# A change to a kernel

A Trainium2 kernel in Tile for eight cores. Each change is traced through the code before it is run; then its result is given, and at the end why.

## The inputs

From the reference program:

~~~python
D_MODEL = 1024
BATCH = 1
SEQ = 1024
DEPTH = 1
DEC_BATCH = 1
DEC_SEQ = 256
PAST_LEN = 128
GLA_HEADS = 4
GLA_DK = 64
GLA_DV = 128
GLA_GATE_RANK = 16
GLA_GATE_NORMALIZER = 16.0
GLA_CHUNK = 64
FNET_GROUPS = 4
FNET_GROUP_DIM = 128
PEER_HEADS = 8
PEER_NKEYS = 128
PEER_EXPERTS = PEER_NKEYS * PEER_NKEYS
PEER_QDIM = 256
PEER_TOPK = 16
PEER_TOKEN_BLOCK = 128
PLE_DIM = 256
LN_EPS = 1e-5
RMS_EPS = 1e-6
DEEPNORM_ALPHA = (2.0 * DEPTH) ** 0.25
DEEPNORM_BETA = (8.0 * DEPTH) ** -0.25
QK_WIDTH = GLA_HEADS * GLA_DK
V_WIDTH = GLA_HEADS * GLA_DV
F_WIDTH = FNET_GROUPS * FNET_GROUP_DIM
OFF_Q = 0
OFF_K = OFF_Q + QK_WIDTH
OFF_V = OFF_K + QK_WIDTH
OFF_R = OFF_V + V_WIDTH
OFF_AF = OFF_R + V_WIDTH
OFF_AB = OFF_AF + GLA_GATE_RANK
OFF_F = OFF_AB + GLA_GATE_RANK
IN_COLS = OFF_F + F_WIDTH
kernel_name = 'hybrid_gla_fnet_peer_encoder'
_drawn_inputs = setup_float32
def setup_float32(seed: int = 0) -> dict:
    key = jax.random.key(0)
    ks = jax.random.split(key, 27)
    f32 = jnp.float32
    nrm = lambda k, shape, scale: jax.random.normal(k, shape, f32) * scale
    d = D_MODEL
    return {
        'x_prompt': nrm(ks[0], (BATCH, SEQ, d), 1.0),
        'x_sample': nrm(ks[1], (DEC_BATCH, DEC_SEQ, d), 1.0),
        'p_prompt': nrm(ks[2], (DEPTH, BATCH, SEQ, PLE_DIM), 1.0),
        'p_sample': nrm(ks[3], (DEPTH, DEC_BATCH, DEC_SEQ, PLE_DIM), 1.0),
        'w_in': nrm(ks[4], (DEPTH, d, IN_COLS), d ** -0.5),
        'w_af2': nrm(ks[5], (DEPTH, GLA_GATE_RANK, QK_WIDTH), GLA_GATE_RANK ** -0.5),
        'b_af': nrm(ks[6], (DEPTH, QK_WIDTH), 0.1),
        'w_ab2': nrm(ks[7], (DEPTH, GLA_GATE_RANK, QK_WIDTH), GLA_GATE_RANK ** -0.5),
        'b_ab': nrm(ks[8], (DEPTH, QK_WIDTH), 0.1),
        'gla_norm_g': 1.0 + nrm(ks[9], (DEPTH, GLA_DV), 0.02),
        'w_ao': nrm(ks[10], (DEPTH, V_WIDTH, d), V_WIDTH ** -0.5),
        'w_fo': nrm(ks[11], (DEPTH, F_WIDTH, d), F_WIDTH ** -0.5),
        'w_mg': nrm(ks[12], (DEPTH, d, 2 * d), d ** -0.5),
        'b_mg': nrm(ks[13], (DEPTH, 2 * d), 0.02),
        'w_o': nrm(ks[14], (DEPTH, d, d), DEEPNORM_BETA * d ** -0.5),
        'ln1_g': 1.0 + nrm(ks[15], (DEPTH, d), 0.02),
        'ln1_b': nrm(ks[16], (DEPTH, d), 0.02),
        'w_pq': nrm(ks[17], (DEPTH, d, PEER_HEADS * PEER_QDIM), d ** -0.5),
        'peer_keys': nrm(ks[18], (DEPTH, PEER_HEADS, 2, PEER_NKEYS, PEER_QDIM // 2), (PEER_QDIM // 2) ** -0.5),
        'peer_u': nrm(ks[19], (DEPTH, PEER_EXPERTS, d), d ** -0.5),
        'peer_v': nrm(ks[20], (DEPTH, PEER_EXPERTS, d), DEEPNORM_BETA),
        'w_pg': nrm(ks[21], (DEPTH, d, d), d ** -0.5),
        'w_pe': nrm(ks[22], (DEPTH, PLE_DIM, d), DEEPNORM_BETA * PLE_DIM ** -0.5),
        'ln2_g': 1.0 + nrm(ks[23], (DEPTH, d), 0.02),
        'ln2_b': nrm(ks[24], (DEPTH, d), 0.02),
    }
def setup_float32(seed=0):
    import zlib
    import numpy as np
    out = dict(_drawn_inputs(seed))
    spreads = {}
    factors = {'b_af': 3.037,
     'b_ab': 3.08,
     'gla_norm_g': 3.555,
     'b_mg': 4.754,
     'ln2_g': 2.903,
     'ln2_b': 2.849}
    for name, (base, spread) in spreads.items():
        noise = np.random.default_rng([zlib.crc32(name.encode()), seed]).standard_normal(out[name].shape)
        drawn = base * np.exp(spread * noise) if base else spread * noise
        out[name] = jnp.asarray(drawn.astype(out[name].dtype))
    for name, factor in factors.items():
        out[name] = (out[name] * factor).astype(out[name].dtype)
    return out
def setup_inputs():
    return {k: jnp.asarray(v).astype(jnp.bfloat16) for k, v in setup_float32(0).items()}
~~~

## The kernel

This version passes the check below. Parts that the changes do not touch are left out, as marked.

~~~python
import numpy as np
import ml_dtypes
import concourse.bass as bass
from concourse import mybir
from concourse.kernels.custom_comms.mesh import (
    tile_mesh_allgather_device,
    tile_mesh_alltoall_device,
    tile_mesh_einops_device,
    tile_mesh_reducescatter_device,
)
BF = mybir.dt.bfloat16
F32 = mybir.dt.float32
I32 = mybir.dt.int32
ACT = mybir.ActivationFunctionType
OP = mybir.AluOpType
AX = mybir.AxisListType
ALPHA = 2.0 ** 0.25
GROUPS = [list(range(8))]
OFF_Q, OFF_K, OFF_V, OFF_R, OFF_A, OFF_F = 0, 256, 512, 1024, 1536, 1568
SEGS = [(0, 1, 16, 0), (1, 1, 8, 16), (2, 1, 5, 24), (3, 1, 4, 29), (4, 1, 3, 33), (5, 3, 2, 36), (8, 8, 1, 42)]
NC_ = 50
WARM = 32
def input_shard_spec():
    c = ("core_a", "core_b", "hbm")
    return {"peer_u": (None, c, None), "peer_v": (None, c, None)}
def _consts():
    bf = ml_dtypes.bfloat16
# ... lines 28 to 40 left out
    def dft(n, half):
        k = np.arange(n)
        out = []
        for d in range(2):
            tt = np.arange(half) if d == 0 else n - 1 - np.arange(half)
            a = 2 * np.pi * ((np.outer(tt, k)) % n) / n
            if n == 1024:
                m = np.concatenate([np.cos(a[:, 0:512]), -np.sin(a[:, 0:512]), np.cos(a[:, 512:514])], 1) / np.sqrt(n)
            else:
                m = np.concatenate([np.cos(a), -np.sin(a)], 1) / np.sqrt(n)
            out.append(m)
        return np.stack(out)
    return (c2.astype(bf), cst.astype(bf), dft(1024, 512).astype(bf), dft(256, 128).astype(bf))
def kernel(tc, ins, outs):
    nc = tc.nc
    V, S, G, T, SY = nc.vector, nc.scalar, nc.gpsimd, nc.tensor, nc.sync
# ... lines 57 to 61 left out
    ds_d = nc.inline_tensor(dsn, "k_ds")
    pid = nc.partition_id()
    hd = pid // 2
    dr = pid % 2
    DS = bass.ds
    from contextlib import ExitStack
    es = ExitStack()
    pool = es.enter_context(tc.tile_pool(name="pers", bufs=1))
    arena = es.enter_context(tc.tile_pool(name="arena", bufs=1))
    psp = es.enter_context(tc.psum_pool(name="ps", bufs=8))
    ET = mybir.EngineType
    es.enter_context(tc.manual_schedule(engines={ET.PE, ET.SP, ET.Activation}))
    KB = 1024
    def ps(shape=None, dt=F32):
        return psp.tile(shape or [128, 512], dt, tag="ps", name="ps")
    def sb(p, shape, dt, name):
        return p.tile(shape, dt, name=name, tag=name)
    def nbytes(shape, dt):
        n = 1
        for d_ in shape[1:]:
            n *= d_
        return n * mybir.dt.size(dt)
    def at(off, shape, dt, name, bufs=1):
        return arena.tile(shape, dt, name=name, tag=name, bufs=bufs, offset=int(off * KB))
    class Bump:
        def __init__(self, lo, hi):
            self.cur, self.hi = int(lo * KB), int(hi * KB)
        def __call__(self, shape, dt, name, bufs=1):
            n = (nbytes(shape, dt) + 31) // 32 * 32
            t = arena.tile(shape, dt, name=name, tag=name, bufs=bufs, offset=self.cur)
            self.cur += n * bufs
            assert self.cur <= self.hi, (name, self.cur, self.hi)
            return t
    c2 = sb(pool, [128, 256], BF, "c2")
    cst = sb(pool, [128, 768], BF, "cst")
# ... lines 97 to 99 left out
    def x_load(b):
        xb = at(58, [128, 1024], BF, "xb", bufs=10)
        if b < 8:
            src = ins["x_prompt"][0, DS(dr * ((7 - 2 * b) * 128) + b * 128, 128), :]
        else:
            src = ins["x_sample"][0, DS(dr * ((1 - 2 * (b - 8)) * 128) + (b - 8) * 128, 128), :]
        SY.dma_start(out=xb[:], in_=src)
        return xb
    xbs = [x_load(0)]
    SY.dma_start(out=c2[:], in_=c2_d[DS(dr, 1), :, :].rearrange("o p f -> (o p) f"))
    dm_n = np.zeros((2, 128, 2), np.float32)
    for d in range(2):
# ... lines 112 to 116 left out
    permd, mask = c2[:, 0:128], c2[:, 128:256]
    ident, rev, dftd, iota = cst[:, 0:128], cst[:, 128:256], cst[:, 256:512], cst[:, 512:640]
    b4_sb = cst[:, 640:768]
    identf = sb(pool, [128, 128], F32, "identf")
# ... lines 121 to 126 left out
    G.memset(epsr[:], 1e-6)
    epsl = sb(pool, [128, 1], F32, "epsl")
    G.memset(epsl[:], 1e-5 / (ALPHA * ALPHA))
    esc = sb(pool, [128, 1], F32, "esc")
    G.memset(esc[0:64, :], 1.0 / 16)
    G.memset(esc[64:128, :], -1.0 / 16)
    stg = sb(pool, [21, 128], BF, "stg")
    col = sb(pool, [128, 21], F32, "col")
    hbmg = sb(pool, [128, 2], F32, "hbmg")
    hglag = sb(pool, [128, 1], F32, "hglag")
    nbias = sb(pool, [128, 1], F32, "nbias")
    def column_params():
        stp = ps([128, 64], BF)
        T.transpose(stp[:, 0:21], stg[:, :], ident[0:21, 0:21])
        V.tensor_copy(out=col[:], in_=stp[:, 0:21])
        V.tensor_scalar_mul(hbmg[:], col[:, 0:2], 0.5)
        V.tensor_scalar_mul(hglag[:], col[:, 18:19], 0.5)
        V.tensor_sub(nbias[:], col[:, 19:20], col[:, 20:21])
        V.scalar_tensor_tensor(out=nbias[:], in0=nbias[:], scalar=dmk[:, 1:2], in1=col[:, 19:20], op0=OP.mult, op1=OP.subtract)
    rab = Bump(114, 143)
    xTo = rab([128, 8, 160], BF, "xTo")
    xaP = rab([128, 1024], BF, "xaP")
    xaS = rab([32, 1024], BF, "xaS")
    orP = rab([128, 8, 128], BF, "orP")
    orS = rab([32, 8, 128], BF, "orS")
    fr = rab([128, 8, 160], BF, "fr")
    osP = rab([128, 8, 128], BF, "osP")
    osS = rab([32, 8, 128], BF, "osS")
    fs = rab([128, 8, 160], BF, "fs")
    rab.cur += 4096
    kb = at(107, [128, 16, 128], BF, "kb")
    keysT = rab([128, 16, 128], BF, "keysT")
    pT = rab([128, 2, 160], BF, "pT")
    ppP = at(47, [128, 256], BF, "ppP")
    ppS = at(47.5, [32, 256], BF, "ppS")
    cp_rr = [0]
    def evac(out, in_):
        cp_rr[0] ^= 1
        if cp_rr[0]:
            V.tensor_copy(out=out, in_=in_)
        else:
            S.copy(out=out, in_=in_)
    ra = Bump(187, 202)
    xT = at(143, [128, 8, 1280], BF, "xT")
    wr = ins["w_in"][0, :, :].rearrange("(k p) c -> p k c", p=128)
    wqk = ra([128, 8, 128], BF, "wqk")
    wva = ra([128, 8, 160], BF, "wva")
    wf = ra([128, 8, 128], BF, "wf")
    wg2 = ra([128, 128], BF, "wg2")
    dfs = ra([128, 512], BF, "dfs")
    vt = ra([128, 10, 128], BF, "vt")
    ktok = ra([128, 10, 64], BF, "ktok")
    r54 = Bump(74, 88.5)
    fT = r54([128, 640], BF, "fT")
    Y = r54([128, 5, 256], BF, "Y")
    aT = r54([128, 1280], BF, "aT")
    wmgc = r54([128, 8, 256], BF, "wmgc")
    dfp = at(98, [128, 4, 1026], BF, "dfp")
    rs32 = Bump(32, 47)
    sp = rs32([128, 1280], F32, "sp")
    Ef = rs32([128, 1280], F32, "Ef")
    B = rs32([128, 10, 128], F32, "B")
    Bf = B[:].rearrange("p c t -> p (c t)")
    GRP = ((0, 512), (512, 512), (1024, 256))
    G.dma_start(out=wg2[0:16, 0:64], in_=ins["w_af2"][0, :, DS(hd * 64, 64)])
    G.dma_start(out=wg2[16:32, 0:64], in_=ins["w_ab2"][0, :, DS(hd * 64, 64)])
    G.dma_start(out=stg[19:20, 0:64], in_=ins["b_af"][:, DS(hd * 64, 64)])
    G.dma_start(out=stg[20:21, 0:64], in_=ins["b_ab"][:, DS(hd * 64, 64)])
    G.dma_start(out=stg[19:20, 64:128], in_=ins["b_af"][:, DS(hd * 64, 64)])
    G.dma_start(out=stg[20:21, 64:128], in_=ins["b_ab"][:, DS(hd * 64, 64)])
    S.dma_start(out=stg[2:10, :], in_=ins["ln1_g"][0, :].rearrange("(k p) -> k p", p=128))
    S.dma_start(out=stg[10:18, :], in_=ins["ln1_b"][0, :].rearrange("(k p) -> k p", p=128))
    S.dma_start(out=stg[18:19, :], in_=ins["gla_norm_g"][:, :])
    G.dma_start(out=stg[0:2, :], in_=ins["b_mg"][0, DS(pid * 256, 256)].rearrange("(k p) -> k p", p=128))
    def va_block(b):
        p = ps()
        for k in range(8):
            mm(p[:, 0:128], xT[:, k, b * 128:(b + 1) * 128], wva[:, k, 0:128], start=(k == 0), stop=(k == 7))
        S.copy(out=vt[:, b, :], in_=p[:, 0:128])
    def gate_rank(g):
        c0, n = GRP[g]
        p = ps()
        for k in range(8):
            q = k % 4
            mm(p[32 * q:32 * q + 32, 0:n], wva[:, k, 128:160], xT[:, k, c0:c0 + n], start=(k < 4), stop=(k > 3), tile_position=(0, 32 * q))
        V.tensor_scalar_mul(aT[:, c0:c0 + n], p[:, 0:n], dmk[:, 0:1])
    def gate_group(g):
        c0, n = GRP[g]
        p = ps()
        mm(p[:, 0:n], wg2[:], aT[:, c0:c0 + n], start=True, stop=True)
        S.activation(out=sp[:, c0:c0 + n], in_=p[:, 0:n], func=ACT.Softplus, scale=-1.0, bias=nbias[:])
    def gate_scan(g):
        c0, n = GRP[g]
        V.tensor_tensor_scan(out=Bf[:, c0:c0 + n], data0=ones[:].to_broadcast([128, n]), data1=sp[:, c0:c0 + n],
                             initial=(Bf[:, c0 - 1:c0] if g == 1 else 0.0), op0=OP.mult, op1=OP.add)
        b0, nb = c0 // 128, n // 128
        (V if g == 2 else G).tensor_tensor(out=Ef[:, c0:c0 + n].rearrange("p (c t) -> p c t", c=nb), in0=B[:, b0:b0 + nb, 63:64].to_broadcast([128, nb, 128]),
                        in1=B[:, b0:b0 + nb, :], op=OP.subtract)
    qkp = []
    def qk_mm(g):
        c0, n = GRP[g]
        p = ps()
        for k in range(8):
            mm(p[:, 0:n], wqk[:, k, :], xT[:, k, c0:c0 + n], start=(k == 0), stop=(k == 7))
        qkp.append(p)
    SY.dma_start(out=wva[:, :, 0:128], in_=wr[:, :, DS(hd * 128 + OFF_V, 128)])
    warm0 = sb(pool, [128, 1], F32, "warm0")
    S.activation(out=warm0[:], in_=wrm[:, 0:1], func=ACT.Softplus)
# ... lines 235 to 239 left out
    for b in range(10):
        if b:
            xbs.append(x_load(b))
        xb = xbs[b]
        if b == 2:
            SY.dma_start(out=wva[:, :, 128:160], in_=wr[:, :, OFF_A:OFF_A + 32])
            SY.dma_start(out=dmk[:], in_=dm_d[DS(dr, 1), :, :].rearrange("o p f -> (o p) f"))
        if b == 3:
            SY.dma_start(out=cst[:], in_=cst_d[:, :])
        if b == 6:
            SY.dma_start(out=wqk[:, :, 0:64], in_=wr[:, :, DS(hd * 64 + OFF_Q, 64)])
            SY.dma_start(out=wqk[:, :, 64:128], in_=wr[:, :, DS(hd * 64 + OFF_K, 64)])
        pt = ps([128, 8, 128], BF)
        for k in range(8):
            T.transpose(pt[:, k, :], xb[:, k * 128:(k + 1) * 128], permd)
        (S.copy if b in (1, 3, 5, 8) else V.tensor_copy)(out=xT[:, :, b * 128:(b + 1) * 128], in_=pt[:])
        if 0 < b < 4:
            va_block(b - 1)
        elif b > 4:
            va_block(b - 2)
        if b == 4:
            V.tensor_copy(out=identf[:], in_=ident)
            V.tensor_copy(out=iotai[:], in_=iota)
            column_params()
            gate_rank(0)
            V.tensor_copy(out=wg2[0:32, 64:128], in_=wg2[0:32, 0:64])
            for q in range(1, 4):
                V.tensor_copy(out=wg2[32 * q:32 * q + 32, :], in_=wg2[0:32, :])
        if b == 8:
            gate_rank(1)
    gate_rank(2)
    gate_group(0)
    gate_scan(0)
    gate_group(1)
    va_block(8)
    gate_group(2)
    for g in (1, 2):
        gate_scan(g)
    va_block(9)
    for g in range(3):
        qk_mm(g)
    order_a.close()
    SY.dma_start(out=wf[:], in_=wr[:, :, DS(hd * 128 + OFF_F, 128)])
    SY.dma_start(out=dfp[:], in_=dp_d[DS(dr, 1), :, :].rearrange("o (b p) f -> p (o b) f", p=128))
    SY.dma_start(out=dfs[:], in_=ds_d[DS(dr, 1), :, :].rearrange("o p f -> (o p) f"))
    SY.dma_start(out=xaP[:], in_=ins["x_prompt"][0, DS(pid * 128, 128), :])
    SY.dma_start(out=xaS[:], in_=ins["x_sample"][0, DS(pid * 32, 32), :])
    def u_load(b):
        ub = at(163, [128, 1024], BF, "ub2", bufs=5) if 10 <= b < 15 else at(48, [128, 1024], BF, "ub", bufs=5)
        SY.dma_start(out=ub[:], in_=ins["peer_u"][0, b * 128:(b + 1) * 128, :])
        return ub
    ubs = [u_load(b) for b in range(5)]
    SY.dma_start(out=kb[:], in_=ins["peer_keys"][0].rearrange("h p k c -> (h p k) c").rearrange("(q i) c -> q i c", i=16))
    SY.dma_start(out=ppP[:], in_=ins["p_prompt"][0, 0, DS(pid * 128, 128), :])
    SY.dma_start(out=ppS[:], in_=ins["p_sample"][0, 0, DS(pid * 32, 32), :])
    SY.dma_start(out=wmgc[:], in_=ins["w_mg"][0, :, DS(pid * 256, 256)].rearrange("(k p) c -> p k c", p=128))
    wrr = at(58, [128, 8, 512], BF, "wrr")
    SY.dma_start(out=wrr[:], in_=ins["w_in"][0, :, OFF_R:OFF_R + 512].rearrange("(k p) c -> p k c", p=128))
    wfo = at(66, [128, 4, 1024], BF, "wfo")
    SY.dma_start(out=wfo[:], in_=ins["w_fo"][0, :, :].rearrange("(k p) c -> p k c", p=128))
    wao = at(90, [128, 4, 1024], BF, "wao")
    SY.dma_start(out=wao[:], in_=ins["w_ao"][0, :, :].rearrange("(k p) c -> p k c", p=128))
    uT = at(0, [128, 8, 2048], BF, "uT")
    def u_tr(b, ub):
        p = ps([128, 8, 128], BF)
        for k in range(8):
            T.transpose(p[:, k, :], ub[:, k * 128:(k + 1) * 128], ident)
        return p
    def u_transpose(b, ub, e):
        u_evac(b, u_tr(b, ub), e)
    def u_evac(b, p, e):
        if e:
            V.tensor_copy(out=uT[:, :, b * 128:(b + 1) * 128], in_=p[:])
        else:
            S.copy(out=uT[:, :, b * 128:(b + 1) * 128], in_=p[:])
    for (c0, n) in GRP:
        S.activation(out=Ef[:, c0:c0 + n], in_=Ef[:, c0:c0 + n], func=ACT.Exp, scale=esc[:])
    gam = sb(pool, [64, 10], F32, "gam")
    V.tensor_sub(gam[:, 0:9], B[0:64, 0:9, 63], B[0:64, 1:10, 63])
    S.activation(out=gam[:, 0:9], in_=gam[:, 0:9], func=ACT.Exp, scale=1.0 / 16)
    rx = Bump(163, 171)
    fp = [ps(), ps()]
    for (c0, n, p) in ((0, 512, fp[0]), (1024, 128, fp[1])):
        for k in range(8):
            mm(p[:, 0:n], wf[:, k, :], xT[:, k, c0:c0 + n], start=(k == 0), stop=(k == 7))
    qk = rx([128, 1280], BF, "qk")
    k0 = rx([64, 1280], BF, "k0")
    for g in range(3):
        c0, n = GRP[g]
        p = qkp[g]
        V.tensor_mul(qk[:, c0:c0 + n], p[:, 0:n], Ef[:, c0:c0 + n])
        S.copy(out=k0[:, c0:c0 + n], in_=qk[64:128, c0:c0 + n])
    rd = Bump(171, 187)
    sc = rd([128, 10, 128], BF, "sc")
    Tb = rd([64, 10, 128], BF, "Tb")
    Vs = rd([64, 10, 128], F32, "Vs")
    for (b0, nb) in ((0, 4), (4, 4), (8, 2)):
        p = ps([128, 4, 64], BF)
        for c in range(nb):
            T.transpose(p[:, c, :], k0[:, (b0 + c) * 128:(b0 + c + 1) * 128], ident[0:64, 0:64])
        S.copy(out=ktok[:, b0:b0 + nb, :], in_=p[:, 0:nb, :])
        p = ps()
        for c in range(nb):
            cc = b0 + c
            mm(p[:, c * 128:(c + 1) * 128], k0[:, cc * 128:(cc + 1) * 128], qk[0:64, cc * 128:(cc + 1) * 128], start=True, stop=True)
        V.scalar_tensor_tensor(out=sc[:, b0:b0 + nb, :], in0=p[:, 0:nb * 128].rearrange("p (c t) -> p c t", c=nb), scalar=3.0e38,
                               in1=mask.unsqueeze(1).to_broadcast([128, nb, 128]), op0=OP.min, op1=OP.mult)
    for (b0, cl) in ((0, range(0, 4)), (4, range(4, 7)), (8, range(8, 9))):
        p = ps()
# ... lines 349 to 351 left out
        for c in cl:
            j = c - b0
            if c in (0, 8):
                V.tensor_copy(out=Vs[:, c, :], in_=p[0:64, j * 128:(j + 1) * 128])
            else:
                V.scalar_tensor_tensor(out=Vs[:, c, :], in0=Vs[:, c - 1, :], scalar=gam[:, c - 1:c], in1=p[0:64, j * 128:(j + 1) * 128],
                                       op0=OP.mult, op1=OP.add)
# ... lines 359 to 361 left out
    for b in range(5):
        p = ps()
        mm(p[:, 0:256], fT[:, b * 128:(b + 1) * 128], dftd, start=True, stop=True)
        S.copy(out=Y[:, b, :], in_=p[:, 0:256])
    pc, pn = ps(), ps()
    pn1 = ps([128, 2], F32)
    for b in range(4):
        mm(pc[:], Y[:, b, 0:128], dfp[:, b, 0:512], start=(b == 0), stop=(b == 3))
        mm(pn1[:], Y[:, b, 0:128], dfp[:, b, 1024:1026], start=(b == 0), stop=(b == 3))
    for b in range(4):
        mm(pn[:], Y[:, b, 128:256], dfp[:, b, 512:1024], start=(b == 0), stop=(b == 3))
    dcs = r54([128, 512], F32, "dcs")
    S.copy(out=dcs[:], in_=pc[:])
    dns = r54([128, 512], F32, "dns")
    S.copy(out=dns[:], in_=pn[:])
    V.tensor_add(fs[:, 0:4, 0:128], dcs[:].rearrange("p (s t) -> p s t", s=4), dns[:].rearrange("p (s t) -> p s t", s=4))
    for s_ in range(5, 8):
        hi = 1024 - 128 * s_
        G.tensor_sub(fs[:, s_, 0:128], dcs[:, hi:hi - 128:-1], dns[:, hi:hi - 128:-1])
    G.tensor_sub(fs[:, 4, 1:128], dcs[:, 511:384:-1], dns[:, 511:384:-1])
    V.tensor_copy(out=fs[:, 4, 0:1], in_=pn1[:, 0:1])
    p = ps()
    for cs in range(2):
        mm(p[:, 0:256], Y[:, 4, cs * 128:(cs + 1) * 128], dfs[:, cs * 256:(cs + 1) * 256], start=(cs == 0), stop=(cs == 1))
    evac(fs[:, :, 128:160], p[:, 0:256].rearrange("p (s t) -> p s t", s=8))
    tile_mesh_alltoall_device(tc, fr[:], fs[:], replica_groups=GROUPS)
    wo = at(98, [128, 8, 1024], BF, "wo")
    SY.dma_start(out=wo[:], in_=ins["w_o"][0, :, :].rearrange("(k p) c -> p k c", p=128))
    keys_v = keysT[:].rearrange("c g (k i) -> c i g k", i=16)
    def keys_transpose(q):
        p = ps([128, 8, 128], BF)
        for k in range(8):
            T.transpose(p[:, k, :], kb[:, 8 * q + k, :], ident)
        for k in range(8):
            (V.tensor_copy if k % 2 else S.copy)(out=keys_v[:, 8 * q + k, :, :], in_=p[:, k, :].rearrange("c (g k) -> c g k", k=8))
    def p_transpose():
        p = ps([128, 2, 160], BF)
        for k in range(2):
            T.transpose(p[:, k, 0:128], ppP[:, k * 128:(k + 1) * 128], ident)
        for k in range(2):
            T.transpose(p[:, k, 128:160], ppS[:, k * 128:(k + 1) * 128], ident[0:32, 0:32])
        S.copy(out=pT[:], in_=p[:])
    def x_transpose(q):
        p = ps([128, 4, 160], BF)
        for k in range(4):
            kk = 4 * q + k
            T.transpose(p[:, k, 0:128], xaP[:, kk * 128:(kk + 1) * 128], ident)
        for k in range(4):
            kk = 4 * q + k
            T.transpose(p[:, k, 128:160], xaS[:, kk * 128:(kk + 1) * 128], ident[0:32, 0:32])
        S.copy(out=xTo[:, 4 * q:4 * q + 4, :], in_=p[:])
    for c0 in (0, 4):
        po = [ps() for _ in range(4)]
        for c in range(c0, c0 + 4):
            mm(po[c - c0][:, 0:128], sc[:, c, :], vt[:, c, :], start=True, stop=(c == 0))
        for c in range(max(c0, 1), c0 + 4):
            mm(po[c - c0][:, 0:128], qk[0:64, c * 128:(c + 1) * 128], Tb[:, c, :], start=False, stop=True)
        for c in range(c0, c0 + 4):
            V.tensor_copy(out=osP[:, DS(dr * (7 - 2 * c) + c, 1), :], in_=po[c - c0][:, 0:128].unsqueeze(1))
        if c0 == 0:
            for c in range(4):
                u_transpose(c, ubs[c], c % 2)
    tile_mesh_alltoall_device(tc, orP[:], osP[:], replica_groups=GROUPS)
    u_transpose(4, ubs[4], 0)
    for q in range(2):
        x_transpose(q)
    keys_transpose(0)
    for c in (8, 9):
        po = [ps() for _ in range(4)]
        for u in range(4):
            mm(po[u][0:32, 0:128], sc[:, c, u * 32:u * 32 + 32], vt[:, c, :], start=True, stop=(c == 8))
        if c == 9:
            for u in range(4):
                mm(po[u][0:32, 0:128], qk[0:64, c * 128 + u * 32:c * 128 + u * 32 + 32], Tb[:, 9, :], start=False, stop=True)
        for u in range(4):
            t = 4 * (c - 8) + u
            V.tensor_copy(out=osS[:, DS(dr * (7 - 2 * t) + t, 1), :], in_=po[u][0:32, 0:128].unsqueeze(1))
    tile_mesh_alltoall_device(tc, orS[:], osS[:], replica_groups=GROUPS)
    keys_transpose(1)
    p_transpose()
    rh = Bump(32, 47)
    hT = rh([128, 8, 160], BF, "hT")
    zT = rh([128, 8, 160], F32, "zT")
    ubs += [u_load(b) for b in range(5, 10)]
    rb = Bump(173, 202)
    M3 = ((0, 3), (3, 3), (6, 2))
    order_b = ExitStack()
    order_b.enter_context(tc.manual_schedule(engines={ET.DVE}))
    rg = Bump(163, 173)
    gst = rg([128, 2, 1280], BF, "gst")
    gsd = rg([128, 8, 2, 160], BF, "gsd")
    for (c0, n) in GRP:
        for m in range(2):
            p = ps()
            for k in range(8):
                mm(p[:, 0:n], wmgc[:, k, m * 128:(m + 1) * 128], xT[:, k, c0:c0 + n], start=(k == 0), stop=(k == 7))
            S.activation(out=gst[:, m, c0:c0 + n], in_=p[:, 0:n], func=ACT.Tanh, scale=0.5, bias=hbmg[:, m:m + 1])
        if c0 < 1024:
            for b in range(c0 // 128, (c0 + n) // 128):
                V.tensor_copy(out=gsd[:, DS(dr * (7 - 2 * b) + b, 1), :, 0:128], in_=gst[:, :, b * 128:(b + 1) * 128].unsqueeze(1))
        else:
            for u in range(8):
                V.tensor_copy(out=gsd[:, DS(dr * (7 - 2 * u) + u, 1), :, 128:160], in_=gst[:, :, 1024 + u * 32:1056 + u * 32].unsqueeze(1))
    rx2 = Bump(143, 163)
    gr2 = rx2([128, 8, 2, 160], BF, "gr2")
    tile_mesh_alltoall_device(tc, gr2[:].rearrange("p r j t -> p r (j t)"), gsd[:].rearrange("p r j t -> p r (j t)"), replica_groups=GROUPS)
    wpq = []
    for q in range(4):
        wpq.append(at(58 + 8 * q, [128, 8, 512], BF, f"wpq{q}"))
    for q in (2,):
        SY.dma_start(out=wpq[q][:], in_=ins["w_pq"][0, :, q * 512:(q + 1) * 512].rearrange("(k p) c -> p k c", p=128))
    ubs += [u_load(b) for b in range(10, 15)]
    frs = rb([128, 4, 160], BF, "frs")
    V.tensor_add(frs[:], fr[:, 0::2, :], fr[:, 1::2, :])
    warm = sb(pool, [128, 1], F32, "warm")
    S.activation(out=warm[:], in_=ones[:], func=ACT.Ln)
    aoT = rb([128, 4, 160], BF, "aoT")
    osq, ot, rr, op_ = [], [], [], []
    for q in range(2):
        p = ps([128, 2, 160], F32)
        for j in range(2):
            h = 2 * q + j
            mm(p[:, j, 0:128], orP[:, 2 * h, :], ident, start=True, stop=False)
            mm(p[:, j, 0:128], orP[:, 2 * h + 1, :], rev, start=False, stop=True)
        for j in range(2):
            h = 2 * q + j
            mm(p[:, j, 128:160], orS[:, 2 * h, :], ident[0:32, 0:32], start=True, stop=False)
            mm(p[:, j, 128:160], orS[:, 2 * h + 1, :], rev[0:32, 96:128], start=False, stop=True)
        osq.append(rb([128, 2, 160], BF, f"osq{q}"))
        S.activation(out=osq[q][:], in_=p[:], func=ACT.Square)
        op_.append(p)
    srT = [rb([128, 2, 160], F32, f"srT{q}") for q in range(2)]
    pr = []
    for q in range(2):
        p = ps([128, 2, 160], F32)
        for h in range(2):
            for k in range(8):
                mm(p[:, h, :], wrr[:, k, (2 * q + h) * 128:(2 * q + h + 1) * 128], xTo[:, k, :], start=(k == 0), stop=(k == 7))
        pr.append(p)
        if q == 0:
            for q2 in range(2):
                p2 = ps([128, 2, 160], F32)
                mm(p2[:], onesb[:], osq[q2][:], start=True, stop=True)
                rr.append(rb([128, 2, 160], F32, f"rr{q2}"))
                S.activation(out=rr[q2][:], in_=p2[:], func=ACT.Ln, scale=1.0 / 128, bias=epsr[:])
    for q in range(2):
        S.activation(out=rr[q][:], in_=rr[q][:], func=ACT.Exp, scale=-0.5)
    for q in range(2):
        S.activation(out=srT[q][:], in_=pr[q][:], func=ACT.Tanh, scale=0.5)
        V.scalar_tensor_tensor(out=srT[q][:], in0=srT[q][:], scalar=1.0, in1=pr[q][:], op0=OP.add, op1=OP.mult)
        ot.append(rb([128, 2, 160], F32, f"ot{q}"))
        V.scalar_tensor_tensor(out=ot[q][:], in0=op_[q][:], scalar=hglag[:], in1=srT[q][:], op0=OP.mult, op1=OP.mult)
        V.tensor_mul(aoT[:, 2 * q:2 * q + 2, :], ot[q][:], rr[q][:])
    def gated(out, r, p):
        if r % 2:
            V.scalar_tensor_tensor(out=out[:, :, 0:128], in0=gr2[:, r, :, 127::-1], scalar=1.0, in1=p[:, :, 0:128], op0=OP.add, op1=OP.mult)
            V.scalar_tensor_tensor(out=out[:, :, 128:160], in0=gr2[:, r, :, 159:127:-1], scalar=1.0, in1=p[:, :, 128:160], op0=OP.add, op1=OP.mult)
        else:
            V.scalar_tensor_tensor(out=out, in0=gr2[:, r, :, :], scalar=1.0, in1=p[:], op0=OP.add, op1=OP.mult)
    bf2 = rb([128, 8, 160], F32, "bf2")
    for r in range(4):
        p = ps([128, 2, 160], F32)
        for j in range(2):
            m = 2 * r + j
            for k in range(4):
                mm(p[:, j, :], wfo[:, k, m * 128:(m + 1) * 128], frs[:, k, :], start=(k == 0), stop=(k == 3))
        gated(bf2[:, 2 * r:2 * r + 2, :], 4 + r, p)
    for b in range(5, 9):
        u_transpose(b, ubs[b], b < 7)
    for q in (0, 1, 3):
        SY.dma_start(out=wpq[q][:], in_=ins["w_pq"][0, :, q * 512:(q + 1) * 512].rearrange("(k p) c -> p k c", p=128))
        if q == 1:
            ubs.append(u_load(15))
    S.activation(out=warm[:], in_=ones[:], func=ACT.Sqrt)
    mg = rb([128, 8, 160], BF, "mg")
    for r in range(4):
        p = ps([128, 2, 160], F32)
        for j in range(2):
            m = 2 * r + j
            for k in range(4):
                mm(p[:, j, :], wao[:, k, m * 128:(m + 1) * 128], aoT[:, k, :], start=(k == 0), stop=(k == 3))
        t1 = rx2([128, 2, 160], F32, f"t1_{r}")
        gated(t1[:], r, p)
        (V if r > 1 else G).tensor_tensor(out=mg[:, 2 * r:2 * r + 2, :], in0=t1[:], in1=bf2[:, 2 * r:2 * r + 2, :], op=OP.add)
    for b in (9, 10):
        u_transpose(b, ubs[b], 0)
    wpe = at(90, [128, 2, 1024], BF, "wpe")
    SY.dma_start(out=wpe[:], in_=ins["w_pe"][0, :, :].rearrange("(k p) c -> p k c", p=128))
    zb = rb([128, 8, 160], BF, "zb")
    zq = rb([128, 8, 160], BF, "zq")
    for (m0, nm_) in M3:
        p = ps([128, 3, 160], F32)
        for m in range(m0, m0 + nm_):
            for k in range(8):
                mm(p[:, m - m0, :], wo[:, k, m * 128:(m + 1) * 128], mg[:, k, :], start=(k == 0), stop=(k == 7))
        ms = slice(m0, m0 + nm_)
        V.scalar_tensor_tensor(out=zT[:, ms, :], in0=p[:, 0:nm_, :], scalar=0.5 / ALPHA, in1=xTo[:, ms, :], op0=OP.mult, op1=OP.add)
        S.activation(out=zq[:, ms, :], in_=zT[:, ms, :], func=ACT.Square)
        V.tensor_copy(out=zb[:, ms, :], in_=zT[:, ms, :])
    p1 = ps([128, 160], F32)
    p2 = ps([128, 160], F32)
    for ks in (range(0, 6), range(6, 8)):
        for (p, zz) in ((p1, zb), (p2, zq)):
            for k in ks:
                mm(p[:], onesb[:], zz[:, k, :], start=(k == 0), stop=(k == 7))
    up = [u_tr(b, ubs[b]) for b in range(11, 16)]
    base = {"P": at(130, [128, 1024], F32, "baseP"), "S": at(134, [128, 256], F32, "baseS")}
    pe_ = [ps(), ps(), ps([128, 256], F32)]
    for hf in range(2):
        for k in range(2):
            mm(pe_[hf][:], pT[:, k, 0:128], wpe[:, k, hf * 512:hf * 512 + 512], start=(k == 0), stop=(k == 1))
    for k in range(2):
        for q in range(4):
            mm(pe_[2][32 * q:32 * q + 32, :], pT[:, k, 128:160], wpe[:, k, 256 * q:256 * q + 256], start=(k == 0), stop=(k == 1), tile_position=(0, 32 * q))
    mean = rb([128, 160], F32, "mean")
    V.tensor_scalar_mul(mean[:], p1[:], 1.0 / 1024)
    var = rb([128, 160], F32, "var")
    V.tensor_mul(var[:], mean[:], mean[:])
    V.scalar_tensor_tensor(out=var[:], in0=p2[:], scalar=1.0 / 1024, in1=var[:], op0=OP.mult, op1=OP.subtract)
    V.tensor_scalar(out=var[:], in0=var[:], scalar1=0.0, scalar2=1e-5 / (ALPHA * ALPHA), op0=OP.max, op1=OP.add)
    S.activation(out=var[:], in_=var[:], func=ACT.Sqrt)
    def norm(k0_, nk, e, stat, op):
        zs = zT[:, k0_:k0_ + nk, :]
        e.tensor_tensor(out=zs, in0=zs, in1=stat[:].unsqueeze(1).to_broadcast([128, nk, 160]), op=op)
    norm(6, 2, G, mean, OP.subtract)
    norm(3, 3, G, mean, OP.subtract)
    norm(0, 3, V, mean, OP.subtract)
    V.reciprocal(out=var[:], in_=var[:])
# ... lines 590 to 592 left out
    for b in (11, 12):
        u_evac(b, up[b - 11], 0)
    for kk in range(8):
        if kk % 2:
            S.activation(out=hT[:, kk, :], in_=zT[:, kk, :], func=ACT.Identity, scale=col[:, 2 + kk:3 + kk], bias=col[:, 10 + kk:11 + kk])
        else:
            e = G if kk == 6 else V
            e.tensor_scalar(out=hT[:, kk, :], in0=zT[:, kk, :], scalar1=col[:, 2 + kk:3 + kk], scalar2=col[:, 10 + kk:11 + kk], op0=OP.mult, op1=OP.add)
    for b in (13, 14, 15):
        u_evac(b, up[b - 11], 1)
    for hf in range(2):
        S.copy(out=base["P"][:, hf * 512:hf * 512 + 512], in_=pe_[hf][:])
    S.copy(out=base["S"][:], in_=pe_[2][:])
    order_b.close()
    hall = at(143, [128, 8, 8, 160], BF, "hall")
    tile_mesh_allgather_device(tc, hall[:], hT[:], "R p k t -> S p R k t", replica_groups=GROUPS)
    wpg = at(98, [128, 8, 1024], BF, "wpg")
    SY.dma_start(out=wpg[:], in_=ins["w_pg"][0, :, :].rearrange("(k p) c -> p k c", p=128))
    sk = at(163, [128, 20, 128], I32, "sk")
    rq = Bump(173, 183)
    qhi = rq([128, 16, 160], BF, "qhi")
    qlo = rq([128, 16, 160], BF, "qlo")
    iob = iotai[:].unsqueeze(1).to_broadcast([128, 4, 128])
    def pack(q, p):
        V.scalar_tensor_tensor(out=sk[:, 4 * q:4 * q + 4, :], in0=p[:].bitcast(I32).rearrange("p (u k) -> p u k", u=4), scalar=-128,
                               in1=iob, op0=OP.bitwise_and, op1=OP.bitwise_or)
    def scores(q):
        p = ps()
        for u in range(4):
            m = 4 * q + u
            mm(p[:, u * 128:(u + 1) * 128], qhi[:, m, 0:128], keysT[:, m, :], start=True, stop=False)
            mm(p[:, u * 128:(u + 1) * 128], qlo[:, m, 0:128], keysT[:, m, :], start=False, stop=True)
        pack(q, p)
    for q in range(4):
        for u in range(4):
            m = 4 * q + u
            p = ps()
            for k in range(8):
                mm(p[:, 0:160], wpq[q][:, k, u * 128:(u + 1) * 128], hT[:, k, :], start=(k == 0), stop=(k == 7))
            S.copy(out=qhi[:, m, :], in_=p[:, 0:160])
            V.tensor_sub(qlo[:, m, :], p[:, 0:160], qhi[:, m, :])
            if q and u == 0:
# ... lines 635 to 637 left out
    for qd in range(4):
        for u in range(4):
            m = 4 * qd + u
            o = p[32 * qd:32 * qd + 32, u * 128:(u + 1) * 128]
            mm(o, qhi[:, m, 128:160], keysT[:, m, :], start=True, stop=False, tile_position=(0, 32 * qd))
            mm(o, qlo[:, m, 128:160], keysT[:, m, :], start=False, stop=True, tile_position=(0, 32 * qd))
    pack(4, p)
    rl = Bump(122, 130)
    ph = ps([128, 8, 128], BF)
    for k in range(8):
        T.transpose(ph[:, k, :], hT[:, k, 0:128], ident)
    phf = ph[:].rearrange("p k d -> p (k d)")
    for hf in range(2):
# ... lines 651 to 655 left out
        S.activation(out=tg[:], in_=p[:], func=ACT.Tanh, scale=0.5)
        V.scalar_tensor_tensor(out=tg[:], in0=tg[:], scalar=1.0, in1=base["P"][:, sl], op0=OP.add, op1=OP.mult)
        V.scalar_tensor_tensor(out=base["P"][:, sl], in0=tg[:], scalar=0.5 / ALPHA, in1=phf[:, sl], op0=OP.mult, op1=OP.add)
# ... lines 659 to 662 left out
    for k in range(2):
        for q in range(4):
            mm(p3[32 * q:32 * q + 32, k * 128:(k + 1) * 128], hT[:, 2 * q + k, 128:160], ident, start=True, stop=True, tile_position=(0, 32 * q))
    tg = rl([128, 256], F32, "tgS")
    S.activation(out=tg[:], in_=p[:], func=ACT.Tanh, scale=0.5)
    V.scalar_tensor_tensor(out=tg[:], in0=tg[:], scalar=1.0, in1=base["S"][:], op0=OP.add, op1=OP.mult)
    V.scalar_tensor_tensor(out=base["S"][:], in0=tg[:], scalar=0.5 / ALPHA, in1=p3[:], op0=OP.mult, op1=OP.add)
    ent = at(48, [128, 3, 160], F32, "ent")
    gAs = [at(58, [128, 16, 4, 8, 16], BF, "gA0"), at(74, [128, 16, 4, 8, 16], BF, "gA1"), at(90, [128, 16, 2, 8, 16], BF, "gA2")]
    CK = ((0, 64), (64, 64), (128, 32))
    def u_group(ck, i):
        t0, n = CK[ck]
        p = ps([128, 8, n], F32)
        for k in range(8):
            mm(p[:], uT[:, k, i * 128:(i + 1) * 128], hall[:, :, k, t0:t0 + n], start=(k == 0), stop=(k == 7))
        S.activation(out=gAs[ck][:, i, :, :, :].rearrange("p j r t -> p r j t"),
                     in_=p[:].rearrange("p r (j t) -> p r j t", t=16), func=ACT.Gelu)
# ... lines 680 to 685 left out
    def top16(dst, src, tmp, fill=-3.0e38):
        V.max(out=dst[:, 0:8], in_=src)
        V.match_replace(out=tmp, in_to_replace=dst[:, 0:8], in_values=src, imm_value=fill)
        V.max(out=dst[:, 8:16], in_=tmp)
# ... lines 690 to 692 left out
    V.tensor_scalar(out=ixi[:], in0=vt_[:].bitcast(I32), scalar1=127, scalar2=None, op0=OP.bitwise_and)
    ixf = rs_([128, 20, 16], F32, "ixf")
    V.tensor_copy(out=ixf[:], in_=ixi[:])
# ... lines 696 to 698 left out
    for (dst, srct, e) in ((cand, vt_, V), (code, ixf, G)):
        s1, s2 = srct[:, 0::2, :], srct[:, 1::2, :]
        for (a0, na, nb, off) in SEGS:
# ... lines 702 to 704 left out
            elif na == 1:
                i0, i1 = s1[:, :, a0:a0 + 1].to_broadcast([128, 10, nb]), s2[:, :, 0:nb]
            else:
                o = o.rearrange("p h (a b) -> p h a b", a=na)
                i0 = s1[:, :, a0:a0 + na].unsqueeze(3).to_broadcast([128, 10, na, nb])
                i1 = s2[:, :, 0:nb].unsqueeze(2).to_broadcast([128, 10, na, nb])
            e.tensor_tensor(out=o, in0=i0, in1=i1, op=OP.add)
    tv = rs_([128, 10, 16], F32, "tv")
# ... lines 713 to 715 left out
    V.tensor_tensor(out=msk[:], in0=cand[:], in1=tv[:, :, 15:16].to_broadcast([128, 10, NC_]), op=OP.is_ge)
    ex = rs_([128, 10, NC_], F32, "ex")
    V.tensor_tensor(out=ex[:], in0=cand[:], in1=tv[:, :, 0:1].to_broadcast([128, 10, NC_]), op=OP.subtract)
    S.activation(out=ex[:], in_=ex[:], func=ACT.Exp)
# ... lines 720 to 722 left out
    Z = sb(pool, [128, 10], F32, "Z")
    V.tensor_reduce(out=Z[:], in_=ex[:], axis=AX.X, op=OP.add)
    rz = sb(pool, [128, 10], F32, "rz")
    V.reciprocal(out=rz[:], in_=Z[:])
    exi = rs_([128, 10, NC_], I32, "exi")
    V.tensor_scalar(out=exi[:], in0=ex[:], scalar1=1023.0, scalar2=None, op0=OP.mult)
    key = rs_([128, 10, NC_], F32, "key")
    V.scalar_tensor_tensor(out=key[:], in0=code[:], scalar=1024.0, in1=exi[:], op0=OP.mult, op1=OP.add)
# ... lines 731 to 736 left out
    V.tensor_copy(out=ki[:], in_=kv[:])
    iwj = rk2([128, 3, 10, 16], F32, "iwj")
    kt = rk2([128, 3, 10, 16], I32, "kt")
    V.tensor_scalar(out=kt[:, 0], in0=ki[:], scalar1=17, scalar2=None, op0=OP.logical_shift_right)
    V.tensor_scalar(out=kt[:, 1], in0=ki[:], scalar1=10, scalar2=127, op0=OP.logical_shift_right, op1=OP.bitwise_and)
    V.tensor_scalar(out=kt[:, 2], in0=ki[:], scalar1=1023, scalar2=None, op0=OP.bitwise_and)
    V.tensor_copy(out=iwj[:, 0:2], in_=kt[:, 0:2])
    V.scalar_tensor_tensor(out=iwj[:, 2], in0=kt[:, 2], scalar=1.0 / 1023.0, in1=rz[:].unsqueeze(2).to_broadcast([128, 10, 16]),
                           op0=OP.mult, op1=OP.mult)
    for i in range(8, 12):
# ... lines 747 to 750 left out
    V.tensor_copy(out=ent[:, :, 0:128], in_=p[:])
# ... lines 752 to 755 left out
        V.tensor_copy(out=ent[32 * qd:32 * qd + 32, :, 128:160], in_=p[:, :, 32 * qd:32 * qd + 32])
# ... lines 757 to 760 left out
    def g_quad(c, q):
        if q == 0:
            gss.append(at(98, [128, 8, 16, 32], BF, "gs", bufs=2))
            grs.append(at(114, [128, 8, 16, 32], BF, "gr", bufs=2))
        gs = gss[c]
# ... lines 766 to 773 left out
        S.copy(out=gs[:, :, :, q * 4:q * 4 + 4].rearrange("p s i t -> p t (s i)"), in_=p[:])
    def g_send(c):
        tile_mesh_alltoall_device(tc, grs[c][:].rearrange("p r i t -> p r (i t)"), gss[c][:].rearrange("p s i t -> p s (i t)"), replica_groups=GROUPS)
    def g_mul(c):
        for jj in range(2):
            ga = gAs[c // 2][:, :, 2 * (c % 2) + jj, :, :]
            V.tensor_mul(ga, ga, grs[c][:, :, :, jj * 16:jj * 16 + 16].rearrange("p r i t -> p i r t"))
# ... lines 781 to 798 left out
        SY.dma_start(out=vv[:, 4 * q:4 * q + 4, :], in_=ins["peer_v"][0, q * 512:(q + 1) * 512, :].rearrange("(i p) d -> p i d", p=128))
# ... lines 800 to 806 left out
        SY.dma_start(out=bc2[q::4, 0, :], in_=ins["ln2_g"][0:1, q * 256:(q + 1) * 256].to_broadcast([32, 256]))
        SY.dma_start(out=bc2[q::4, 1, :], in_=ins["ln2_b"][0:1, q * 256:(q + 1) * 256].to_broadcast([32, 256]))
    yq = rf([128, 5, 256], BF, "yq")
    ones4 = sb(pool, [128, 128], F32, "ones4")
    V.tensor_copy(out=ones4[:], in_=b4_sb)
    zsq = rf([128, 256], BF, "zsq")
    fin = {}
    H_ALL = slice(0, 128)
    def finish_stats(s_, y, ph=H_ALL):
        z = rf([128, 256], F32, f"z2_{s_}")
        mv = sb(pool, [128, 2], F32, f"mv2_{s_}")
        V.scalar_tensor_tensor(out=z[ph, :], in0=y, scalar=1.0 / ALPHA, in1=baseq[ph, min(s_, 4), :], op0=OP.mult, op1=OP.add, accum_out=mv[ph, 0:1])
        S.activation(out=zsq[ph, :], in_=z[ph, :], func=ACT.Square, accum_out=mv[ph, 1:2])
        fin[s_] = (z, mv)
    def finish_mean(s_, ph=H_ALL):
        z, mv = fin[s_]
        pm = ps([128, 2], F32)
        mm(pm[ph, :], ones4[ph, ph], mv[ph, :], start=True, stop=True)
        fin[s_] = (z, pm)
# ... lines 826 to 830 left out
        V.scalar_tensor_tensor(out=mq[ph, 2:3], in0=mq[ph, 0:1], scalar=mq[ph, 0:1], in1=mq[ph, 1:2], op0=OP.mult, op1=OP.subtract)
        V.tensor_scalar(out=mq[ph, 2:3], in0=mq[ph, 2:3], scalar1=0.0, scalar2=-1.0, op0=OP.min, op1=OP.mult)
        S.activation(out=mq[ph, 3:4], in_=mq[ph, 2:3], func=ACT.Sqrt, bias=epsl[ph, :])
        V.scalar_tensor_tensor(out=z[ph, :], in0=z[ph, :], scalar=mq[ph, 0:1], in1=bc2[ph, 0, :], op0=OP.subtract, op1=OP.mult)
        V.reciprocal(out=mq[ph, 3:4], in_=mq[ph, 3:4])
        ob = rf([128, 256], BF, f"ob{s_}")
        V.scalar_tensor_tensor(out=ob[ph, :], in0=z[ph, :], scalar=mq[ph, 3:4], in1=bc2[ph, 1, :], op0=OP.mult, op1=OP.add)
        def send():
            oa = oas[s_ % 3]
            tile_mesh_einops_device(tc, oa[ph, :, :], ob[ph, :], repeat="R p f -> S p R f", replica_groups=GROUPS, stream="out")
            if s_ < 4:
                ov = outs[0][0, :, :].rearrange("(r p) f -> r p f", p=128)[:, 32 * s_:32 * s_ + 32, :]
            else:
                ov = outs[1][0, :, :].rearrange("(r p) f -> r p f", p=32)[:, ph.start // 4:ph.stop // 4, :]
            SY.dma_start(out=ov.rearrange("r t (q f) -> (t q) r f", q=4), in_=oa[ph, :, :])
# ... lines 846 to 848 left out
    S.activation(out=warm2[:], in_=ones[:], func=ACT.Sqrt)
    order_f = ExitStack()
    order_f.enter_context(tc.manual_schedule(engines={ET.DVE}))
    def values(j, i, c0, n, p):
        mm(p[:, 0:n], gAs[j // 4][:, i, j % 4, :, :].rearrange("p r t -> p (r t)"), vv[:, i, c0:c0 + n],
           start=(i == 0), stop=(i == 15))
# ... lines 855 to 867 left out
        V.tensor_copy(out=ys[:, 0:512], in_=pp[0][:])
        S.copy(out=ys[:, 512:1024], in_=pp[1][:])
# ... lines 870 to 875 left out
        for (c0, n) in ((0, 512), (512, 256), (768, 256)):
# ... lines 877 to 893 left out
    py = ps([128, 256], F32)
# ... lines 895 to 902 left out
~~~

## The check

Each version is built for the chip and then run in the instruction-level simulator with its race detector on. The run must end, and the outputs must be finite and agree with the reference within bounds. A version can fail by a data race, a semaphore race, a deadlock, NaN or inf, wrong values, a read of memory that it has not written, or a refusal by the build. The simulator fills memory that was never written with NaN and refuses most reads of bytes that still belong to an earlier tile. Tile gives a tile its slot at its first write; tiles of one tag take their slots in the order in which the code first writes them, while other ready work may be reordered; a deadlock over slots is found when the kernel is built.

## Change 1, to the kernel above

~~~diff
--- before.py
+++ after.py
@@ -145,8 +145,6 @@
         V.scalar_tensor_tensor(out=nbias[:], in0=nbias[:], scalar=dmk[:, 1:2], in1=col[:, 19:20], op0=OP.mult, op1=OP.subtract)
     rab = Bump(114, 143)
     xTo = rab([128, 8, 160], BF, "xTo")
-    xaP = rab([128, 1024], BF, "xaP")
-    xaS = rab([32, 1024], BF, "xaS")
     orP = rab([128, 8, 128], BF, "orP")
     orS = rab([32, 8, 128], BF, "orS")
     fr = rab([128, 8, 160], BF, "fr")
@@ -154,11 +152,8 @@
     osS = rab([32, 8, 128], BF, "osS")
     fs = rab([128, 8, 160], BF, "fs")
     rab.cur += 4096
-    kb = at(107, [128, 16, 128], BF, "kb")
     keysT = rab([128, 16, 128], BF, "keysT")
     pT = rab([128, 2, 160], BF, "pT")
-    ppP = at(47, [128, 256], BF, "ppP")
-    ppS = at(47.5, [32, 256], BF, "ppS")
     cp_rr = [0]
     def evac(out, in_):
         cp_rr[0] ^= 1
@@ -282,16 +277,14 @@
     SY.dma_start(out=wf[:], in_=wr[:, :, DS(hd * 128 + OFF_F, 128)])
     SY.dma_start(out=dfp[:], in_=dp_d[DS(dr, 1), :, :].rearrange("o (b p) f -> p (o b) f", p=128))
     SY.dma_start(out=dfs[:], in_=ds_d[DS(dr, 1), :, :].rearrange("o p f -> (o p) f"))
-    SY.dma_start(out=xaP[:], in_=ins["x_prompt"][0, DS(pid * 128, 128), :])
-    SY.dma_start(out=xaS[:], in_=ins["x_sample"][0, DS(pid * 32, 32), :])
-    def u_load(b):
-        ub = at(163, [128, 1024], BF, "ub2", bufs=5) if 10 <= b < 15 else at(48, [128, 1024], BF, "ub", bufs=5)
-        SY.dma_start(out=ub[:], in_=ins["peer_u"][0, b * 128:(b + 1) * 128, :])
-        return ub
-    ubs = [u_load(b) for b in range(5)]
-    SY.dma_start(out=kb[:], in_=ins["peer_keys"][0].rearrange("h p k c -> (h p k) c").rearrange("(q i) c -> q i c", i=16))
-    SY.dma_start(out=ppP[:], in_=ins["p_prompt"][0, 0, DS(pid * 128, 128), :])
-    SY.dma_start(out=ppS[:], in_=ins["p_sample"][0, 0, DS(pid * 32, 32), :])
+    uT = at(0, [128, 8, 2048], BF, "uT")
+    for (r0, nr) in ((0, 512), (512, 512), (1024, 384)):
+        SY.dma_start_transpose(out=uT[:, :, r0:r0 + nr], in_=ins["peer_u"][0, r0:r0 + nr, :])
+    SY.dma_start_transpose(out=xTo[:, :, 0:128], in_=ins["x_prompt"][0, DS(pid * 128, 128), :])
+    SY.dma_start_transpose(out=xTo[:, :, 128:160], in_=ins["x_sample"][0, DS(pid * 32, 32), :])
+    SY.dma_start_transpose(out=keysT[:].rearrange("c g k -> c (g k)").unsqueeze(1), in_=ins["peer_keys"][0].rearrange("h p k c -> (h p k) c"))
+    SY.dma_start_transpose(out=pT[:, :, 0:128], in_=ins["p_prompt"][0, 0, DS(pid * 128, 128), :])
+    SY.dma_start_transpose(out=pT[:, :, 128:160], in_=ins["p_sample"][0, 0, DS(pid * 32, 32), :])
     SY.dma_start(out=wmgc[:], in_=ins["w_mg"][0, :, DS(pid * 256, 256)].rearrange("(k p) c -> p k c", p=128))
     wrr = at(58, [128, 8, 512], BF, "wrr")
     SY.dma_start(out=wrr[:], in_=ins["w_in"][0, :, OFF_R:OFF_R + 512].rearrange("(k p) c -> p k c", p=128))
@@ -299,14 +292,15 @@
     SY.dma_start(out=wfo[:], in_=ins["w_fo"][0, :, :].rearrange("(k p) c -> p k c", p=128))
     wao = at(90, [128, 4, 1024], BF, "wao")
     SY.dma_start(out=wao[:], in_=ins["w_ao"][0, :, :].rearrange("(k p) c -> p k c", p=128))
-    uT = at(0, [128, 8, 2048], BF, "uT")
+    def u_load(b):
+        ub = at(48, [128, 1024], BF, "ub", bufs=5)
+        SY.dma_start(out=ub[:], in_=ins["peer_u"][0, b * 128:(b + 1) * 128, :])
+        return ub
     def u_tr(b, ub):
         p = ps([128, 8, 128], BF)
         for k in range(8):
             T.transpose(p[:, k, :], ub[:, k * 128:(k + 1) * 128], ident)
         return p
-    def u_transpose(b, ub, e):
-        u_evac(b, u_tr(b, ub), e)
     def u_evac(b, p, e):
         if e:
             V.tensor_copy(out=uT[:, :, b * 128:(b + 1) * 128], in_=p[:])
@@ -387,29 +381,6 @@
     tile_mesh_alltoall_device(tc, fr[:], fs[:], replica_groups=GROUPS)
     wo = at(98, [128, 8, 1024], BF, "wo")
     SY.dma_start(out=wo[:], in_=ins["w_o"][0, :, :].rearrange("(k p) c -> p k c", p=128))
-    keys_v = keysT[:].rearrange("c g (k i) -> c i g k", i=16)
-    def keys_transpose(q):
-        p = ps([128, 8, 128], BF)
-        for k in range(8):
-            T.transpose(p[:, k, :], kb[:, 8 * q + k, :], ident)
-        for k in range(8):
-            (V.tensor_copy if k % 2 else S.copy)(out=keys_v[:, 8 * q + k, :, :], in_=p[:, k, :].rearrange("c (g k) -> c g k", k=8))
-    def p_transpose():
-        p = ps([128, 2, 160], BF)
-        for k in range(2):
-            T.transpose(p[:, k, 0:128], ppP[:, k * 128:(k + 1) * 128], ident)
-        for k in range(2):
-            T.transpose(p[:, k, 128:160], ppS[:, k * 128:(k + 1) * 128], ident[0:32, 0:32])
-        S.copy(out=pT[:], in_=p[:])
-    def x_transpose(q):
-        p = ps([128, 4, 160], BF)
-        for k in range(4):
-            kk = 4 * q + k
-            T.transpose(p[:, k, 0:128], xaP[:, kk * 128:(kk + 1) * 128], ident)
-        for k in range(4):
-            kk = 4 * q + k
-            T.transpose(p[:, k, 128:160], xaS[:, kk * 128:(kk + 1) * 128], ident[0:32, 0:32])
-        S.copy(out=xTo[:, 4 * q:4 * q + 4, :], in_=p[:])
     for c0 in (0, 4):
         po = [ps() for _ in range(4)]
         for c in range(c0, c0 + 4):
@@ -418,14 +389,7 @@
             mm(po[c - c0][:, 0:128], qk[0:64, c * 128:(c + 1) * 128], Tb[:, c, :], start=False, stop=True)
         for c in range(c0, c0 + 4):
             V.tensor_copy(out=osP[:, DS(dr * (7 - 2 * c) + c, 1), :], in_=po[c - c0][:, 0:128].unsqueeze(1))
-        if c0 == 0:
-            for c in range(4):
-                u_transpose(c, ubs[c], c % 2)
     tile_mesh_alltoall_device(tc, orP[:], osP[:], replica_groups=GROUPS)
-    u_transpose(4, ubs[4], 0)
-    for q in range(2):
-        x_transpose(q)
-    keys_transpose(0)
     for c in (8, 9):
         po = [ps() for _ in range(4)]
         for u in range(4):
@@ -437,12 +401,10 @@
             t = 4 * (c - 8) + u
             V.tensor_copy(out=osS[:, DS(dr * (7 - 2 * t) + t, 1), :], in_=po[u][0:32, 0:128].unsqueeze(1))
     tile_mesh_alltoall_device(tc, orS[:], osS[:], replica_groups=GROUPS)
-    keys_transpose(1)
-    p_transpose()
     rh = Bump(32, 47)
     hT = rh([128, 8, 160], BF, "hT")
     zT = rh([128, 8, 160], F32, "zT")
-    ubs += [u_load(b) for b in range(5, 10)]
+    ubs = {b: u_load(b) for b in range(11, 16)}
     rb = Bump(173, 202)
     M3 = ((0, 3), (3, 3), (6, 2))
     order_b = ExitStack()
@@ -470,7 +432,6 @@
         wpq.append(at(58 + 8 * q, [128, 8, 512], BF, f"wpq{q}"))
     for q in (2,):
         SY.dma_start(out=wpq[q][:], in_=ins["w_pq"][0, :, q * 512:(q + 1) * 512].rearrange("(k p) c -> p k c", p=128))
-    ubs += [u_load(b) for b in range(10, 15)]
     frs = rb([128, 4, 160], BF, "frs")
     V.tensor_add(frs[:], fr[:, 0::2, :], fr[:, 1::2, :])
     warm = sb(pool, [128, 1], F32, "warm")
@@ -526,12 +487,8 @@
             for k in range(4):
                 mm(p[:, j, :], wfo[:, k, m * 128:(m + 1) * 128], frs[:, k, :], start=(k == 0), stop=(k == 3))
         gated(bf2[:, 2 * r:2 * r + 2, :], 4 + r, p)
-    for b in range(5, 9):
-        u_transpose(b, ubs[b], b < 7)
     for q in (0, 1, 3):
         SY.dma_start(out=wpq[q][:], in_=ins["w_pq"][0, :, q * 512:(q + 1) * 512].rearrange("(k p) c -> p k c", p=128))
-        if q == 1:
-            ubs.append(u_load(15))
     S.activation(out=warm[:], in_=ones[:], func=ACT.Sqrt)
     mg = rb([128, 8, 160], BF, "mg")
     for r in range(4):
@@ -543,8 +500,6 @@
         t1 = rx2([128, 2, 160], F32, f"t1_{r}")
         gated(t1[:], r, p)
         (V if r > 1 else G).tensor_tensor(out=mg[:, 2 * r:2 * r + 2, :], in0=t1[:], in1=bf2[:, 2 * r:2 * r + 2, :], op=OP.add)
-    for b in (9, 10):
-        u_transpose(b, ubs[b], 0)
     wpe = at(90, [128, 2, 1024], BF, "wpe")
     SY.dma_start(out=wpe[:], in_=ins["w_pe"][0, :, :].rearrange("(k p) c -> p k c", p=128))
     zb = rb([128, 8, 160], BF, "zb")
~~~

### Trace

1. The hunks, in order.
   - Hunk 1: `xaP`, `xaS` leave the `rab` bump.
   - Hunk 2: `kb`, `ppP`, `ppS` go; `rab.cur += 4096`, `keysT` and `pT` stay in place in the code.
   - Hunk 3: the loads of those tiles and of `ubs` 0 to 4 go. Eight `SY.dma_start_transpose` calls write `uT` (rows 0 to 1407), `xTo`, `keysT` and `pT`.
   - Hunk 4: `u_load` moves and loses tag `ub2`; `u_transpose` goes.
   - Hunks 5 to 7: the PE transposes for keys, p, x and u blocks 0 to 4 go, with their `ps` tiles and evacuations.
   - Hunk 7 also makes `ubs` a dict for blocks 11 to 15.
   - Hunks 8 to 10: the loads of blocks 10 to 15 and the transposes of blocks 5 to 10 go.

2. Hunk 1 moves addresses. Do the tiles after `xTo` still sit clear of fixed-offset tiles? `rab = Bump(114, 143)` starts at byte 116736. Offsets relative to it, old layout: `xTo` 0–2560, `xaP` –4608, `xaS` –6656, `orP` –8704, `orS` –10752, `fr` –13312, `osP` –15360, `osS` –17408, `fs` –19968, gap –24064, `keysT` 24064–28160, `pT` –28800. The limit is 29696.

3. New layout: `xTo` 0–2560, `orP` –4608, `orS` –6656, `fr` –9216, `osP` –11264, `osS` –13312, `fs` –15872, gap –19968, `keysT` 19968–24064, `pT` 24064–24704. Everything behind `xTo` has moved down by 4096 bytes. The bump's assertion holds, since it checks only the upper end.

4. Two of the fixed tiles in this range: `"P": at(130, [128, 1024], F32, "baseP")` takes 4096 bytes at relative 16384–20480, and `"S": at(134, [128, 256], F32, "baseS")` takes 20480–21504. In the old layout they covered parts of `osS`, `fs` and the gap, and ended before `keysT` at 24064. In the new one `baseP` shares 19968–20480 with `keysT`, and `baseS` lies entirely inside `keysT`. Whether this matters depends on lifetimes.

5. Lifetime of `keysT`: first written by the new SP transpose, issued before `wmgc` is loaded. Its printed readers are the matmuls in `scores(q)` and in the `qd` loop, `mm(o, qhi[:, m, 128:160], keysT[:, m, :], ...)`. The latter stand after the all-gather of `hT`, and need `qhi` for all 16 values of m.
   Lifetime of `base`: first written by `S.copy(out=base["P"][:, hf * 512:hf * 512 + 512], in_=pe_[hf][:])` and `S.copy(out=base["S"][:], in_=pe_[2][:])`, just before `order_b.close()`. It is read again in the gate code after `pack(4, p)`. So `base` is first written while `keysT` still has readers to come.

6. Can that first write simply be delayed? It takes its bytes only when `keysT` is released, and `keysT` is released after the `qd` matmuls. Those need `S.copy(out=qhi[:, m, :], in_=p[:, 0:160])`. Activation is under `manual_schedule(engines={ET.PE, ET.SP, ET.Activation})`, whose `es` stack is entered at the top, so the ACT stream keeps code order: base copies first, `qhi` copies after. The chain is: the base copy waits for the release of `keysT`; that waits for the `qd` matmuls; those wait for the `qhi` copies; those stand behind the base copy on ACT. It is a closed cycle over slots, and no reordering of other engines opens it. The last `S.copy` into `baseS` closes the same cycle independently.

7. Could `base` take its bytes first instead? `keysT` is written by SP, also in code order, and the base copies need `pe_`, hence `wpe`, loaded by SP far behind that transpose. So `keysT` holds the bytes first.

8. Remaining places: are the transposed values right? For `uT` the old code gave `uT[p, k, b*128+t]` = u[b*128+t, k*128+p]; a 512-row transpose into `uT[:, :, 0:512]` means the same if column blocks go to dim 1. Rows 512+512+384 = 1408 end at block 10, and `up` covers 11 to 15, so each block has a writer before `u_group` reads it.

9. Keys: the old load put row q*16+i at `kb[q, i]`, and `keys_v` wrote it at g, k*16+i with q = 8g+k, that is row g*128 + k*16 + i. The new `c (g k)` view is the plain row order, so the two agree.

10. Operand rules for the transpose: the Trainium skill's DMA page asks for HWDGE, an SBUF destination, 2-byte elements, a partition count in multiples of 16 and 32-byte alignment. SP issues them, all are bf16, row counts are 512, 384, 128, 32 and 2048, and `xTo[:, :, 128:160]` starts at byte 256 with pitch 320. Each of these fits. That page does not say which 3-D output forms the builder takes. All new transposes are issued from SP, so the two-stream corruption the same page warns of has no second stream in the printed code.

11. Names and slots: `ubs[b]` is used only for 11 to 15, and the dict has those keys. Tag `ub` has five slots of 2 KiB at 48–58, five loads, no reuse. Its old overlap with `ub2` is gone. `uT` at 0–32 is now written earlier, but no tile of `arena` written before it lies below 32; `sp`, `Ef` and `B` begin at 32. `gst`, `gsd` at 163 no longer share with `ub2`. These close.

12. Weighing: the certain fault is the unmoved `base` at 130 and 134 KiB against `keysT`, which slid to 133.5–137.5 KiB when 4096 bytes left the bump. With ACT in code order, the write of `base` and the release of `keysT` wait on each other on every schedule, so the build should report a deadlock before any value is computed. A refusal of a transpose operand is the lesser possibility. Forecast: deadlock found at build.

Verdict before the run: it deadlocks (chance of passing: 5 in 100).

### Result

The version deadlocked.

~~~text
concourse.bass_interp.DeadlockException: Deadlock detected!
Tile baseP_1187 (needed by I-1231, InstTensorCopy from kernel.py::559) is waiting for a slot of tag 'baseP' (without tag= or offset=, a tile's tag is its name) of pool 'arena' (bufs=1); live tiles on the bytes of that tag's free slots: keysT_145.
If tiles on the same bytes must be live at the same time, give one of them other bytes, for example with offset= or a larger ring window.
Core 0, ins I-1232, InstTensorCopy from kernel.py::559 deadlocked waiting for instruction I-1231, InstTensorCopy from kernel.py::559 to start in instruction I-1232
Core 0, ins I-1233, InstTensorCopy from kernel.py::560 deadlocked waiting for instruction I-1232, InstTensorCopy from kernel.py::559 to start in instruction I-1233
Core 0, ins I-1256, InstTensorCopy from kernel.py::587 deadlocked waiting for instruction I-1233, InstTensorCopy from kernel.py::560 to start in instruction I-1256
Core 0, ins I-1257, InstTensorTensor from kernel.py::588 deadlocked waiting for instruction I-1256, InstTensorCopy from kernel.py::587 to complete in instruction I-1257
Core 0, ins I-1267, InstTensorCopy from kernel.py::587 deadlocked waiting for instruction I-1256, InstTensorCopy from kernel.py::587 to start in instruction I-1267
Core 0, ins I-1268, InstTensorTensor from kernel.py::588 deadlocked waiting for instruction I-1267, InstTensorCopy from kernel.py::587 to complete in instruction I-1268
Core 0, ins I-1278, InstTensorCopy from kernel.py::587 deadlocked waiting for instruction I-1267, InstTensorCopy from kernel.py::587 to start in instruction I-1278
Core 0, ins I-1290, InstTensorTensor from kernel.py::588 de
~~~

## Trying a fix

Steps 3 to 6 found this fault: `baseP_1187` waits on live `keysT_145`. I-1231 and I-1232 (559) are the `baseP` halves, I-1233 (560) `baseS`, 587 the `qhi` copy. The message is cut at line 588. The bump must skip 8192 bytes, returning `keysT` to relative 24064.

~~~diff
--- before.py
+++ after.py
@@ -152,5 +152,5 @@
     osS = rab([32, 8, 128], BF, "osS")
     fs = rab([128, 8, 160], BF, "fs")
-    rab.cur += 4096
+    rab.cur += 8192
     keysT = rab([128, 16, 128], BF, "keysT")
     pT = rab([128, 2, 160], BF, "pT")
~~~

`keysT` returns to relative 24064–28160 and `pT` ends at 28800, below the limit of 29696. `fs` ends at 15872, below `baseP` at 16384, and `baseS` ends at 21504, below `keysT`, so the base copies wait for neither. The risk is what the deadlock hid: the layout that each `dma_start_transpose` writes and its ordering beside the mesh sends. The tracing had accepted those calls, which favours a pass. Chance of passing: 77 in 100.

The patched version passed the check.

The patched version passed, though not on a chip. The run bears out the added bytes as a cure for the fault found at build, and shows that the check accepts the eight transposes and their values. No order is added and all the transposes of the change stay. The patch gives up only the 4096 bytes that `xaP` and `xaS` had freed in the bump.

## Why change 1 failed

The rule, stated by the message, is that a tile cannot take bytes on which another tile is live. Before the change, `xaP` and `xaS`, 2048 bytes each, kept `keysT` at relative 24064, beyond the end of `baseS` at 21504. The assertion of `Bump` checked only the upper end, so nothing guarded that distance. Restoring it removes the overlap and so cures the fault for the check.

On a chip. The build stops while the instructions are being ordered, so no program exists and nothing reaches a chip.

The trace in hindsight. Steps 4 to 6 decided it: the addresses, the lifetimes and the ACT order hold. Step 11 has a false statement: it says of tag `ub` that its "old overlap with `ub2` is gone". There was none: five slots of 2 KiB put `ub` at 48 to 58 KiB and `ub2` at 163 to 173 KiB. The words that follow, on `gst` and `gsd` at 163, hold: those tiles did share bytes with `ub2`. The slip does not touch the forecast. The pass of the patched version settles step 10's doubt about the 3-D outputs for the build and the simulator, and bears out steps 8 and 9 on values.

To carry over. When tiles are removed from a bump allocator that shares a range with fixed-offset tiles, recompute the byte range of every later tile against those offsets and compare lifetimes; the bump's upper-limit assertion does not see such an overlap.
